# A change to a kernel

A Trainium2 kernel in raw Bass. Each change is traced through the code before it is run; then its result is given, and at the end why.

## The inputs

From the reference program:

~~~python
D_MODEL = 1024
BATCH = 1
SEQ = 512
DEPTH = 2
GRID_W = 64
CTX_LEN = 256
D_FF = 4 * D_MODEL
N_MOD = 6
MLA_HEADS = 8
QK_NOPE = 64
QK_ROPE = 32
QK_DIM = QK_NOPE + QK_ROPE
V_DIM = 64
MLA_WIDTH = MLA_HEADS * V_DIM
Q_LORA = 256
KV_LORA = 128
AXIS_DIM = QK_ROPE // 2
ROPE_THETA = 10000.0
Q_BLOCK = 128
SM_SCALE = 1.0 / math.sqrt(QK_DIM)
CONF_WIDTH = 256
CONF_K = 31
SC_WIDTH = 256
SC_K = 3
MIX_WIDTH = MLA_WIDTH + CONF_WIDTH + SC_WIDTH
Q_END = Q_LORA
KV_START = Q_END
KV_END = KV_START + KV_LORA
ROPE_END = KV_END + QK_ROPE
CONF_END = ROPE_END + 2 * CONF_WIDTH
IN_WIDTH = CONF_END + 3 * SC_WIDTH
EPS = 1e-6
DEPTH_2 = 1
HEAD_DIM = 64
ROPE_DIMS = HEAD_DIM // 4
ROPE_THETA_2 = 500000.0
NORM_EPS = 1e-6
NEG_INF = -1e30
NSA_HEADS = 8
NSA_KV_GROUPS = 2
NSA_Q_PER_KV = NSA_HEADS // NSA_KV_GROUPS
CMP_BLOCK = 32
CMP_STRIDE = 16
CMP_HIDDEN = 256
SLC_BLOCK = 64
SLC_TOPN = 16
FORCE_SCORE = 1e3
WIN = 512
NSA_QBLOCK = 64
DIL_PATTERNS = ((128, 1), (512, 4), (2048, 16))
def setup_inputs(seed=0):
    out = dict(first_inputs(seed))
    for name, value in second_inputs(seed + 1).items():
        if name != "x":
            out[name + "_2"] = value
    return out
def setup_inputs(seed=0):
    import zlib
    import numpy as np
    out = dict(_drawn_inputs(seed))
    spreads = {}
    factors = {'g_q': 4.124,
     'conf_dw_b': 3.534,
     'conf_ln_b': 4.733,
     'norm1_g_2': 4.546,
     'nsa_q_norm_2': 8.0,
     'nsa_k_norm_2': 8.0,
     'cmp_pe_k_2': 6.522,
     'dil_q_norm_2': 8.0,
     'dil_k_norm_2': 8.0,
     'cmp_pe_v_2': 6.922,
     'norm2_g_2': 8.0}
    for name, (base, spread) in spreads.items():
        noise = np.random.default_rng([zlib.crc32(name.encode()), seed]).standard_normal(out[name].shape)
        drawn = base * np.exp(spread * noise) if base else spread * noise
        out[name] = __import__('jax').numpy.asarray(drawn.astype(out[name].dtype))
    for name, factor in factors.items():
        out[name] = (out[name] * factor).astype(out[name].dtype)
    return out
~~~

## The kernel

This version passes the check below. Parts that the changes do not touch are left out, as marked.

~~~python
from contextlib import ExitStack
import numpy as np
import concourse.bass as bass
from concourse import mybir
ALU = mybir.AluOpType
ACT = mybir.ActivationFunctionType
AX = mybir.AxisListType
F32 = mybir.dt.float32
FR = mybir.dt.float32r
U32 = mybir.dt.uint32
EPS = 1e-6
NEG = -1e30
# ... lines 13 to 34 left out
PART_OF = {event: part for part, events in {
# ... lines 36 to 70 left out
class Signal:
    def __init__(self, sem, step):
        self.sem, self.step, self.value, self.at = sem, step, 0, {}
# ... lines 74 to 76 left out
class Engine:
    def __init__(self, k, e):
        self.k, self.e, self.seen, self.recent, self.split_to = k, e, {}, None, -1
    def wait_ge(self, name, key):
        if self.k.counting:
            return
        part = PART_OF.get(name, name)
        s = self.k.signals[part]
        value = s.at[name, key]
        if self.seen.get(part, 0) < value:
            self.seen[part] = value
            self.e.wait_ge(s.sem, value)
    def done(self, name, key, step=1):
        part = PART_OF.get(name, name)
        s = self.k.signals.get(part)
        if s is None:
            s = self.k.signals[part] = Signal(self.k.nc.alloc_semaphore(f"s_{part}"), step)
        s.value += step
        assert self.k.counting or s.at[name, key] == s.value, (name, key)
        s.at[name, key] = s.value
        if step == 1:
            self.recent = (name, key)
        return s.sem, step
    def landed(self, name, key=0):
        return self.done(name, key, 16)
# ... lines 102 to 107 left out
class Ring:
    def __init__(self, bufs):
        self.bufs, self.at = bufs, {}
# ... lines 111 to 113 left out
    def take(self, eng, key, *ends):
        i, before = self.free.pop(0)
        for end in before:
            eng.wait_ge(*end)
        self.at[key] = self.bufs[i]
        if ends:
            self.free.append((i, ends))
        else:
            self.held[key] = i
        return self.bufs[i]
    def give(self, key, *ends):
        self.free.append((self.held.pop(key), ends))
    def of(self, key):
        return self.at.get(key, self.bufs[0])
class Linear:
    def __init__(self, name, nslab, K, ncol, segs, hh, hl, ready, ends, side=1, order=None, lat=None, view=None):
        self.name, self.nslab, self.K, self.ncol, self.hh, self.hl = name, nslab, K, ncol, hh, hl
        self.segs = segs if callable(segs) else lambda c: segs
        self.ready, self.ends, self.side, self.order = ready, ends, side, order or list(range(K))
        self.lat, self.view = lat, view or (lambda buf, kk, z: buf[:, kk, z])
        self.per = ncol // 128
        self.n = nslab * self.per
        self.end = ("chunk", (name, self.n - 1))
    def groups(self):
        c = 0
        while c < self.n:
            g = list(range(c, c + (self.side if c == 0 else 1)))
# ... lines 141 to 146 left out
class Room:
    def __init__(self, nc, at):
        self.nc, self.at = nc, at
    def tensor(self, name, shape, dt=F32):
# ... lines 151 to 153 left out
        t = self.nc.alloc_sbuf_tensor_at(name, shape, dt, offset=self.at)
        self.at += (size + 31) // 32 * 32
        return t
def memory(k, nc, io):
    base = Room(nc, (nc.sbuf_base + 63) // 64 * 64)
    new = base.tensor
    k.X = new("X", [128, 8, 768])
    y_at = base.at
    k.Y = new("Y", [128, 8, 768])
    k.stage = [new(f"stage{i}", [128, SLAB]) for i in range(2)]
    at = base.at
    k.WH = [new(f"WH{i}", [128, SLAB], FR) for i in range(2)]
    k.WL = [new(f"WL{i}", [128, SLAB], FR) for i in range(2)]
    ta_at = base.at
    k.ta = [new(f"TA{i}", [128, 768]) for i in range(2)]
    k.WKV = nc.alloc_sbuf_tensor_at("WKV", [128, 1024], F32, offset=base.at)
# ... lines 170 to 173 left out
    k.ones = new("ones", [128, 128])
# ... lines 175 to 177 left out
    r = Room(nc, base.at)
    new = r.tensor
    k.cols = [new(f"cols{i}", [128, 165]) for i in range(2)]
    k.MODs = [new(f"MODs{i}", [128, 48, 2]) for i in range(2)]
    k.mrow = [new(f"mrow{i}", [128, 256]) for i in range(2)]
# ... lines 183 to 196 stand in the diff
    k.AHm = nc.alloc_sbuf_tensor_at("AHm", [128, 4, 768], FR, offset=r.at)
    k.ALm = nc.alloc_sbuf_tensor_at("ALm", [128, 4, 768], FR, offset=r.at + 12288)
    h = Room(nc, z.at)
    k.HH = h.tensor("HH", [128, 8, 768], FR)
    k.HL = h.tensor("HL", [128, 8, 768], FR)
# ... lines 202 to 212 stand in the diff
    k.MX = new("MX", [128, 2, 64])
    k.ACC = new("ACC", [128, UW - 32])
    k.fold = new("fold", [128, 64])
    s = Room(nc, base.at)
    new = s.tensor
    k.HH2 = new("HH2", [128, 8, 512], FR)
    k.HL2 = new("HL2", [128, 8, 512], FR)
    after_h2 = s.at
    k.cosN = new("cosN", [128, 512])
    k.sinN = new("sinN", [128, 512])
    k.rotN = new("rotN", [128, 128])
    k.bones = new("bones", [128, 128])
    k.ob = [new(f"OB{i}", [128, 512])[:, :] for i in range(2)] + [t[:, 0:512] for t in k.td]
    new = Room(nc, s.at).tensor
# ... lines 227 to 234 left out
    k.cosC = new("cosC", [128, 32])
    k.sinC = new("sinC", [128, 32])
# ... lines 237 to 255 left out
    new = Room(nc, s.at).tensor
# ... lines 257 to 262 left out
    new = Room(nc, s.at).tensor
# ... lines 264 to 268 left out
def peer_memory(k, nc, at, ta_at, y_at, yflat):
    def put(name, shape, offset, dt=F32):
        return nc.alloc_sbuf_tensor_at(name, shape, dt, offset=offset)
    hp_at, lp_at, g_at = at, at + 16384, at + 32768
# ... lines 273 to 278 left out
    new = Room(nc, ga_at + 6144).tensor
# ... lines 280 to 313 left out
    k.ub = [put(f"UB{i}", [128, 1024], o) for i, o in enumerate((y_at, lp_at + 12288, qp3_at, td_at))]
    new = Room(nc, late_at).tensor
# ... lines 316 to 448 left out
        for kk in range(8):
# ... lines 450 to 459 left out
        mm = pe.e.transpose(p[:, 512 + 128 * j:640 + 128 * j], k.mrow[mod_turn(l, s) % 2][:, 128 * j:128 * j + 128], k.ident[:, :])
# ... lines 461 to 470 left out
        before = (l, i - 2) if i >= 2 else (l - 1, i + 22)
# ... lines 472 to 478 left out
def vector_mod_close(k, dve, l, s):
# ... lines 480 to 482 left out
    dve.e.tensor_reduce(m, p[:, 512:768].rearrange("p (c g r) -> p c r g", c=2, g=4)[:, :, 0:2, :], AX.X,
                        ALU.add).then_inc(*dve.done("mod_sum", (l, s)))
    dve.wait_ge("mod_sum", (l, s))
    dve.e.tensor_tensor(
        m, m, k.cols[l][:, o:o + 2].rearrange("p (c v) -> p c v", v=1).broadcast_to([128, 2, 2]),
        ALU.add).then_inc(*dve.done("mod_set", (l, s)))
def vector_scales(k, dve, l, dst, m, g, plus):
    dve.wait_ge("mod_set", (l, 4 * m + 3))
    for v in range(2):
        dve.e.scalar_tensor_tensor(k.AB[:, dst, :, v], k.MODs[l][:, 8 * m:8 * m + 8, v], plus, k.cols[l][:, g:g + 8],
                                   ALU.add, ALU.mult).then_inc(*dve.done("scale", (l, dst, v)))
# ... lines 494 to 504 left out
        for part in parts:
# ... lines 506 to 570 left out
def vector_square_sum(k, dve, name, c, a, b):
    t, before = k.TA.of((name, c)), k.TA.of((name, c - 1))
# ... lines 573 to 575 left out
    dve.e.tensor_tensor(t[:, a:b], t[:, a:b], before[:, a:b], ALU.add).then_inc(*dve.done("sq_sum", (name, c)))
# ... lines 577 to 582 left out
        for (s0, sn) in segs:
# ... lines 584 to 591 left out
    for (s0, sn) in segs:
        mm = pe.e.matmul(p[:, s0:s0 + sn], k.ones[:, :], t[:, s0:s0 + sn], start=(c == 0), stop=(c == n - 1))
# ... lines 594 to 610 left out
def scalar_norm_split(k, act, name, n, segs, shift, hh, *free, between=None):
    for c in range(n):
        if between:
            between(k, act, c)
        for (s0, sn) in segs:
# ... lines 616 to 618 left out
            for end in free:
                act.wait_ge(*end)
# ... lines 621 to 625 left out
def vector_norm_split(k, dve, name, src, segs, scale, shift, hh, hl, *free, between=None):
    def low(c):
        t = k.TD.of((name, c))
        for (s0, sn) in segs:
# ... lines 630 to 632 left out
            for end in free:
                dve.wait_ge(*end)
# ... lines 635 to 645 left out
        for (s0, sn) in segs:
# ... lines 647 to 662 left out
        for (s0, sn) in segs:
# ... lines 664 to 669 left out
    for (s0, sn) in segs:
# ... lines 671 to 685 left out
        t, before = ring.of((kind, y, c)), ring.of((kind, y, c - 1))
# ... lines 687 to 706 left out
def tensor_moment(k, pe, y, l, c, segs):
# ... lines 708 to 710 left out
    for m, o in enumerate(MOMENTS if c > 5 else MOMENTS[0:2]):
# ... lines 712 to 714 left out
        for (s0, sn) in segs:
            v, n, z = which(s0), sn // 4, o + s0 // 4
            gain = [None, k.AB[:, 5, c, v:v + 1], k.AB[:, 3, 7, v:v + 1] if c == 7 else None][m]
            w = k.ones[:, 0:32] if gain is None else gain.broadcast_to([128, 32])
# ... lines 719 to 728 left out
        mm = pe.e.matmul(p[:, 256 * q:256 * q + n], k.ident[:, 32 * q:32 * q + 1].broadcast_to([128, 128]), t[:, o:o + n],
                         start=True, stop=True)
# ... lines 731 to 749 left out
        for (s0, sn) in segs:
# ... lines 751 to 754 left out
def vector_roots(k, dve, names, segs, slab, xx, ss):
# ... lines 756 to 767 left out
    dve.e.scalar_tensor_tensor(u, p[:, MOMENTS[2]:MOMENTS[2] + n], 2.0, u, ALU.mult, ALU.add).then_inc(*dve.done("gains", (y, 1)))
# ... lines 769 to 771 left out
    dve.e.tensor_tensor(ss[:, 0:n], u, xx[:, 0:n], ALU.add).then_inc(*dve.done("summed", y))
# ... lines 773 to 775 left out
def vector_add_norm_split(k, dve, names, slab, segs, gain, scale, shift, hh, hl, *free):
# ... lines 777 to 779 left out
    def low(c):
        u = k.TD.of((x, c))
        for (s0, sn) in segs:
            z = slice(s0, s0 + sn)
            dve.wait_ge("norm_hi", (x, c, s0))
            for end in free:
                dve.wait_ge(*end)
            i = dve.e.scalar_tensor_tensor(hl[:, c, z], u[:, z], shift(c, s0) if shift else 0.0, hh[:, c, z].bitcast(F32),
                                           ALU.add, ALU.subtract)
# ... lines 789 to 793 left out
        for (s0, sn) in segs:
# ... lines 795 to 798 left out
    def added(c):
        dve.wait_ge("norm_t", (y, c, segs[-1][0]))
        dve.e.tensor_tensor(k.X[:, c, a:b], k.X[:, c, a:b], k.TD.of((y, c))[:, a:b], ALU.add).then_inc(
# ... lines 802 to 808 left out
        for (s0, sn) in segs:
# ... lines 810 to 821 left out
def vector_norm_in_place(k, dve, name, src, segs, gain, key):
# ... lines 823 to 825 left out
    for c, s in enumerate(src):
# ... lines 827 to 831 left out
def pool_start(k, pool, io):
    pool.e.dma_start(k.ident[:, :], io["ident"]).then_inc(*pool.landed("ident"))
    pool.e.dma_start(k.ones[:, :], io["ones"]).then_inc(*pool.landed("ones"))
    for i in range(2):
# ... lines 836 to 842 stand in the diff
    dve.e.memset(k.epsc[:, :], EPS).then_inc(*dve.done("eps", 0))
    dve.e.memset(k.csil[:, :], 0.0).then_inc(*dve.done("csil_zeroed", 0))
    dve.wait_ge("eps", 0)
    for name in ("cols0", "cols1", "cols2", "cosM", "sinM", "x_lat", "x_ctx"):
        dve.wait_ge(name, 0)
    dve.wait_ge("ident", 0)
    dve.e.tensor_tensor(k.fold[:, :], k.ident[:, 0:64], k.ident[:, 64:128], ALU.add).then_inc(*dve.done("fold", 0))
# ... lines 850 to 855 left out
def vector_first_pair(k, dve, j):
# ... lines 857 to 860 left out
    for v in range(2):
        op = dve.e.scalar_tensor_tensor(k.AB[:, 0, z, v], k.MODs[0][:, 8 + 2 * j:10 + 2 * j, v], 1.0,
                                        k.cols[0][:, G_PRE + 2 * j:G_PRE + 2 * j + 2], ALU.add, ALU.mult)
# ... lines 864 to 895 left out
    for (s0, sn) in (LAT, CTX):
# ... lines 897 to 909 left out
def tensor_start(k, pe):
    name = ("x", 0)
    pe.wait_ge("ident", 0)
    pe.wait_ge("ones", 0)
    p = k.psum.take(pe, ("stat", name))
    for c in range(8):
        t = k.TD.of(("x_sq", c)) if c % 2 else k.TA.of((name, c))
        pe.wait_ge(*(("x_sq", c) if c % 2 else ("square", (name, c))))
        for (s0, sn) in (LAT, CTX):
            n, z = sn // 4, s0 // 4
            for q in range(4):
                mm = pe.e.matmul(p[32 * q:32 * q + 32, z:z + n], k.ones[:, 0:32], t[:, s0 + n * q:s0 + n * q + n],
# ... lines 922 to 931 left out
        mm = pe.e.matmul(p[:, 256 * q:256 * q + 192], k.ident[:, 32 * q:32 * q + 1].broadcast_to([128, 128]),
                         k.RS.of("xx")[:, 192:384], start=True, stop=True)
# ... lines 934 to 940 left out
    if kk in closed:
        tensor_mod_close(k, pe, 0, closed[kk])
    if kk in begun:
# ... lines 944 to 948 left out
def padded(buf, c, s0, sn):
    o = 16 if s0 == 0 else 16 + 512 + 16
    return buf[:, c, o:o + sn]
def z_event(l, kind):
    return "z_dve" if kind[0] in "ac" else "z_act", (l, kind)
# ... lines 954 to 957 left out
def tensor_z(k, pe, l):
    segs = both(l)
    for c in tensor_linear(k, pe, z_linear(k, l), None, None if l else tensor_first):
        if c == 6:
# ... lines 962 to 972 stand in the diff
    else:
        scalar_norm_split(k, act, ("x", 0), 8, [LAT, CTX], shift_of(k, 0, 0), k.HH, between=scalar_first)
    L = z_linear(k, l)
    for c in scalar_linear(k, act, L):
# ... lines 977 to 981 left out
            g = k.G2.take(act, (l, kind), ("z_dve", (l, Z_KINDS[c + 1])))
        act.wait_ge("chunk", (L.name, c))
# ... lines 984 to 990 stand in the diff
            i = act.e.activation(g[:, a:b], p[:, a:b], ACT.Sigmoid)
        elif kind[0] == "h":
# ... lines 993 to 995 left out
        i.then_inc(*act.done("z_act", (l, kind)))
# ... lines 997 to 999 left out
        if kind == "q1":
            act.wait_ge("z_act", (l, "q1"))
            scalar_square(k, act, ("kvn", l), 0, k.ZKV, 0, 768, k.ZS)
            for j in range(2):
                scalar_square(k, act, ("qn", l), j, k.ZQ[:, j, :], a, b, k.ZS)
        if kind == "g1":
            rows = [(("kvn", l), 128, [LAT, CTX], ("kv_normed", l)), (("qn", l), 256, both(l), ("q_normed", l))]
            for name, D, segs, end in rows:
                scalar_rstd_log(k, act, name, 1 if D == 128 else 2, D, segs, k.psum, end)
            for name, D, segs, end in rows:
                scalar_rstd_root(k, act, name, segs)
def vector_z(k, dve, l):
# ... lines 1012 to 1018 left out
    for i, t in enumerate((k.U, k.CH)):
# ... lines 1020 to 1025 left out
    for c in vector_linear(k, dve, L):
# ... lines 1027 to 1034 left out
        dve.wait_ge("z_act", (l, Z_KINDS[c - 1]))
        dve.wait_ge("zeroed", (l, 1))
        for (s0, sn) in L.segs(c):
            i = dve.e.tensor_tensor(padded(dst, j, s0, sn), p[:, s0:s0 + sn], g[:, s0:s0 + sn], ALU.mult)
        i.then_inc(*dve.done("z_dve", (l, kind)))
        if kind == "a1":
            col, segs = k.cols[l], both(l)
            vector_norm_in_place(k, dve, ("kvn", l), [k.ZKV[:, :]], [LAT, CTX], lambda c: col[:, G_KV + c:G_KV + c + 1],
# ... lines 1043 to 1049 stand in the diff
        units += [(h, 128 * qt, 0, 768) for qt in range(4)]
        if l == 0:
            units += [(h, 512 + 128 * qt, 512, 256) for qt in range(2)]
# ... lines 1053 to 1063 left out
def att_order(l):
    units, behind = att_units(l), att_behind(l)
    per = len(units) // 8
    scored, turned, outs, pairs, head, done = [], [], [], [], [], 0
    yield "head", (0, 0)
    for tt in range(4):
        yield "v", tt
    yield "head", (0, 1)
    yield "v", 4
    yield "v", 5
    yield "head", (0, 2)
    for n, u in enumerate(units + [None, None, None]):
# ... lines 1076 to 1079 left out
            if out % 2 == 1:
                pairs.append(out // 2)
        if u is not None:
# ... lines 1083 to 1089 stand in the diff
            yield "behind", behind.pop(0)
        if ended is not None:
            yield "pair", ended
        if len(scored) > 2 or (u is None and scored):
            yield "turn", scored[0]
            turned.append(scored.pop(0))
        if len(turned) > 1 or (u is None and turned):
            v = turned.pop(0)
# ... lines 1098 to 1117 left out
def att_last(l):
    return 640 if l == 0 else 384
def att_count(l):
    return 6 if l == 0 else 4
def tensor_att(k, pe, l):
# ... lines 1123 to 1125 left out
    for kind, u in att_order(l):
        if kind == "head":
            tensor_head(k, pe, l, *u)
        elif kind == "v":
# ... lines 1130 to 1147 stand in the diff
            pe.wait_ge("p_exp", (l, u))
            for b in range(u[3] // 128):
                mm = pe.e.transpose(p[:, 128 * b:128 * b + 128], pb[:, 128 * b:128 * b + 128], k.ident[:, :])
            mm.then_inc(*pe.done("turned", (l, u)))
        elif kind == "values":
            h, q0, k0, kn = u
            if q0 == 0:
# ... lines 1155 to 1158 left out
            for b in range(nb):
                for half in range(2):
                    t = nb * half + b
                    mm = pe.e.matmul(o[64 * half:64 * half + 64, q0:q0 + 128], k.V[:, k0 // 128 + t, 64 * h:64 * h + 64],
# ... lines 1163 to 1165 left out
            if q0 == att_last(l):
# ... lines 1167 to 1191 left out
        elif u[0] == "center":
            p = k.psum.take(pe, ("center", l), ("centered", (l, 1)))
            pe.wait_ge("conv", (l, 5))
            for (s0, sn) in segs:
                for j in range(2):
                    mm = pe.e.matmul(p[:, s0:s0 + sn], k.ones[:, :], k.Y[:, 4 + j, s0:s0 + sn], start=(j == 0), stop=(j == 1))
# ... lines 1198 to 1202 left out
            k.psum.give(("stat", (u[1], l)), ("rstd_ln", (u[1], l)))
    pe.mark(f"att{l}")
    tensor_stat(k, pe, ("att", l), 3, 4, segs)
# ... lines 1206 to 1216 stand in the diff
        pe.wait_ge("q_normed", l)
# ... lines 1218 to 1231 stand in the diff
    act.wait_ge(*z_linear(k, l).end)
    for kind, u in att_order(l):
        if kind == "v":
            act.wait_ge("v_mm", (l, u))
# ... lines 1236 to 1252 stand in the diff
            pb = k.Pb.take(act, (l, u), ("turned", (l, u)))
            act.wait_ge("row_max", (l, u))
            act.e.activation(pb[:, 0:u[3]], k.psum.of(("s", l, u))[:, 0:u[3]], ACT.Exp, bias=k.MX[:, 0, n:n + 1],
                             accum_out=k.MX[:, 1, n:n + 1]).then_inc(*act.done("p_exp", (l, u)))
        elif kind == "turn":
            ptb = k.PTb.take(act, (l, u), ("values", (l, u)))
            act.wait_ge("turned", (l, u))
# ... lines 1260 to 1282 left out
        elif u[0] == "root":
            end = ("conf_normed", (l, 1)) if u[1] == "conf" else ("branch", (l, int(u[1][2])))
            scalar_rstd(k, act, (u[1], l), 2, 256, segs, k.psum, end)
# ... lines 1286 to 1291 left out
def vector_att(k, dve, l):
# ... lines 1293 to 1297 left out
    dve.wait_ge(*z_linear(k, l).end)
    dve.wait_ge("z_act", (l, "b1"))
    if l == 0:
# ... lines 1301 to 1311 stand in the diff
            dve.e.tensor_reduce(k.MX[:, 0, m:m + 1], k.psum.of(("s", l, u))[:, 0:u[3]], AX.X, ALU.max,
                                negate=True).then_inc(*dve.done("row_max", (l, u)))
        elif kind == "out":
# ... lines 1315 to 1324 left out
        elif u[0] == "tap":
            _, i, j, t = u
            buf, taps, w0 = ((k.U, 31, CW), (k.CH, 3, SW))[i]
            src = buf[:, j, 16 + t - taps // 2:16 + t - taps // 2 + n]
            w = col[:, w0 + taps * j + t:w0 + taps * j + t + 1]
            if t == 0:
                if (i, j) != (0, 0):
                    dve.wait_ge("conv", (l, 3 + 2 * i + j))
                if i == 0:
                    op = dve.e.tensor_scalar(k.ACC[:, 0:n], src, w, col[:, DW_B + j:DW_B + j + 1], ALU.mult, ALU.add)
                else:
                    op = dve.e.tensor_scalar(k.ACC[:, 0:n], src, w, None, ALU.mult)
            else:
                dve.wait_ge("tap", (l, i, j, t - 1))
                op = dve.e.scalar_tensor_tensor(k.ACC[:, 0:n], src, w, k.ACC[:, 0:n], ALU.mult, ALU.add)
# ... lines 1340 to 1350 left out
        elif u[0] == "centered":
            dve.wait_ge("center", l)
            for j in range(2):
                dve.e.scalar_tensor_tensor(k.Y[:, 4 + j, a:b], k.psum.of(("center", l))[:, a:b], -1.0 / 256,
                                           k.Y[:, 4 + j, a:b], ALU.mult, ALU.add).then_inc(*dve.done("centered", (l, j)))
# ... lines 1356 to 1360 left out
                                           ALU.mult, ALU.mult).then_inc(*dve.done("conf_normed", (l, j)))
        elif u[0] == "branch":
            c0 = u[1]
# ... lines 1364 to 1378 stand in the diff
    pool.wait_ge(*z_linear(k, l).end)
    pool.wait_ge("norm_lo", (("x", l), 7))
    pool.e.dma_start(k.WQ[:, :, :], io["w_q_b"][l]).then_inc(*pool.landed(f"wq{l}"))
# ... lines 1382 to 1392 left out
def residual(l, part):
    return (("y", l), ("mlp", l)) if part == 0 else (("ymlp", l), ("x", l + 1))
def x_squares(k, l, part):
    return k.mrow[part] if l else k.ACC
# ... lines 1397 to 1418 left out
def scalar_mix(k, act, l):
# ... lines 1420 to 1423 left out
        for (s0, sn) in segs:
# ... lines 1425 to 1439 left out
    scalar_norm_split(k, act, ("mlp", l), 8, segs, shift_of(k, l, 3), k.HH, L.end)
    def high(g, c):
# ... lines 1442 to 1444 left out
        if g > 0:
            act.wait_ge(*down_linear(k, l, g - 1).end)
        act.e.activation(k.AHm[:, c, a:b], k.TA.of((("up", l, g), c))[:, a:b], ACT.Copy).then_inc(
            *act.done("act_hi", (l, g, c)))
    for g in range(8):
        U = up_linear(k, l, g)
# ... lines 1451 to 1475 left out
def vector_mix(k, dve, l):
# ... lines 1477 to 1483 left out
        for (s0, sn) in segs:
# ... lines 1485 to 1506 left out
    for g in range(8):
        U = up_linear(k, l, g)
        for c in vector_linear(k, dve, U):
# ... lines 1510 to 1515 left out
            if g > 0:
                dve.wait_ge(*down_linear(k, l, g - 1).end)
# ... lines 1518 to 1520 left out
        for c in vector_linear(k, dve, D):
            if g > 0:
                dve.wait_ge("chunk", (D.name, c))
                dve.wait_ge("down0" if g == 1 else "down", (l, g - 1, c))
                dve.e.tensor_tensor(k.Y[:, c, a:b], k.Y[:, c, a:b], k.psum.of((D.name, c))[:, a:b], ALU.add).then_inc(
# ... lines 1526 to 1550 left out
    if key[0] in ("ks", "kw"):
# ... lines 1552 to 1569 left out
    if key[0] in ("ks", "kw"):
        return [(0, 128, (k.KS if key[0] == "ks" else k.KW)[:, :])]
    return [(0, 128, head_rows(k, key))]
def tensor_rope(k, pe, key, step):
    n = 31 if key[0] == "kc" else 512
    if step == 2:
# ... lines 1576 to 1578 left out
        pe.e.matmul(p[:, 0:n], k.bones[:, :], t[:, 0:n], start=True, stop=True).then_inc(*pe.done("bones", key))
    elif step == 3:
        p = k.psn.take(pe, ("rot", key), ("rope_sin", key))
        pe.wait_ge("rope_scaled", key)
        pe.wait_ge("rotN", 0)
        pe.e.matmul(p[:, 0:n], k.rotN[:, :], head_rows(k, key), start=True, stop=True).then_inc(*pe.done("rot2", key))
def scalar_rope_raw(k, act, key, src):
    if key[0] not in ("q", "kc"):
# ... lines 1587 to 1593 left out
def scalar_rope_roots(k, act, keys):
    n = 31 if keys and keys[0][0] == "kc" else 512
    for key in keys:
        r, p = k.RS.take(act, key, ("rope_add", key)), k.psn.of(("bones", key))
        act.wait_ge("bones", key)
        act.e.activation(r[:, 0:n], p[:, 0:n], ACT.Ln, bias=k.epsc[:, 0:1], scale=1.0 / 64).then_inc(*act.done("rope_ln", key))
    for key in keys:
# ... lines 1601 to 1603 left out
def vector_rope2(k, dve, key, step):
    n = 31 if key[0] == "kc" else 512
    cos, sin = (k.cosC[:, 0:31], k.sinC[:, 0:31]) if key[0] == "kc" else (k.cosN[:, :], k.sinN[:, :])
    raw, r = head_rows(k, key), k.RS.of(key)
    if step == 2:
# ... lines 1609 to 1611 left out
        dve.e.scalar_tensor_tensor(raw, raw, head_gain(k, key), r[:, 0:n], ALU.mult, ALU.mult).then_inc(
            *dve.done("rope_scaled", key))
    elif step == 3:
        dve.wait_ge("rot2", key)
        dve.wait_ge("sinC" if key[0] == "kc" else "sinN", 0)
        dve.wait_ge("cosC" if key[0] == "kc" else "cosN", 0)
        dve.e.tensor_tensor(r[:, 0:n], k.psn.of(("rot", key))[:, 0:n], sin, ALU.mult).then_inc(*dve.done("rope_sin", key))
        dve.e.tensor_tensor(raw, raw, cos, ALU.mult).then_inc(*dve.done("rope_cos", key))
# ... lines 1620 to 1633 left out
        for kk in range(8):
# ... lines 1635 to 1648 left out
def pool_heads(k, pool, io):
    pool.wait_ge(*down_linear(k, 1, 7).end)
    pool.e.dma_start(k.cosN[:, :], io["cosN"]).then_inc(*pool.landed("cosN"))
    pool.e.dma_start(k.sinN[:, :], io["sinN"]).then_inc(*pool.landed("sinN"))
    pool.e.dma_start(k.rotN[:, :], io["rotN"]).then_inc(*pool.landed("rotN"))
    pool.e.dma_start(k.bones[:, :], io["bones"]).then_inc(*pool.landed("bones_in"))
    pool.e.dma_start(k.W1, io["cmp_w1"]).then_inc(*pool.landed("cmp_w1"))
    pool.e.dma_start(k.PEt[:, :], io["cmp_pe"]).then_inc(*pool.landed("cmp_pe"))
    pool.e.dma_start(k.cosC[:, :], io["cosC"]).then_inc(*pool.landed("cosC"))
    pool.e.dma_start(k.sinC[:, :], io["sinC"]).then_inc(*pool.landed("sinC"))
# ... lines 1659 to 1814 left out
def nsa_order():
    yield [("block_scores", 0)]
    units = [(qt, c, j) for qt in range(4) for c in range(4) for j in range(2)]
    scored, turned = [], []
# ... lines 1819 to 2010 left out
def vector_nsa(k, dve, piece):
    for kind, u in piece:
        if kind == "block_scores":
# ... lines 2014 to 2024 left out
            dve.e.tensor_tensor(pcv, p[:, 0:256].rearrange("p (h c) -> p h c", h=8)[:, :, 0:31], msk,
                                ALU.add).then_inc(*dve.done("bs_masked", u))
# ... lines 2027 to 2031 left out
            dve.e.tensor_reduce(cst[:, 1, :], pcv, AX.X, ALU.add).then_inc(*dve.done("bs_sum", u))
# ... lines 2033 to 2064 left out
def dil_order():
    scored, turned = [], []
# ... lines 2067 to 2125 left out
def pool_gates(k, pool, io):
# ... lines 2127 to 2129 left out
    for hp in range(2):
        for i in range(6):
            pool.wait_ge(*out_end(d_head(hp, i)))
        for name, i, buf in (("dq", 0, k.QD[hp]), ("dk", 1, k.KD[hp])):
            pool.e.dma_start(buf[:, 0, :], io["dqk"][hp, i, 0]).then_inc(*pool.landed(f"{name}{hp}", 0))
# ... lines 2135 to 2257 left out
def vector_merge(k, dve):
# ... lines 2259 to 2274 left out
    for c in vector_linear(k, dve, nsa_up_linear(k)):
# ... lines 2276 to 2278 left out
        dve.e.scalar_tensor_tensor(gb[:, :], gb[:, :], 1.0, k.psn.of(("up_nsa", c))[:, 0:512], ALU.add, ALU.mult).then_inc(
# ... lines 2280 to 2282 left out
        dve.e.tensor_tensor(k.UP[:, c, :], k.UP[:, c, :], gb[:, :], ALU.add).then_inc(*dve.done("upm", c))
# ... lines 2284 to 2286 left out
    for c in vector_linear(k, dve, o2_linear(k)):
        dve.wait_ge("chunk", ("w_o2", c))
        dve.e.tensor_tensor(k.X[:, c, 0:512], k.X[:, c, 0:512], k.psn.of(("w_o2", c))[:, 0:512], ALU.add).then_inc(
# ... lines 2290 to 2316 left out
def scalar_queries(k, act):
    scalar_rstd(k, act, ("p", 0), 8, 1024, [LAT], k.psn, norm_end(("p", 0), 8, [LAT]))
    for c in range(8):
        act.wait_ge("norm_t", (("p", 0), c, 0))
        act.wait_ge(*o2_linear(k).end)
# ... lines 2322 to 2331 left out
def vector_queries(k, dve):
    def low(c):
        dve.wait_ge("norm_hi", (("p", 0), c, 0))
        dve.wait_ge(*o2_linear(k).end)
        dve.e.scalar_tensor_tensor(
            k.LP[:, :, c, :], k.TD.of((("p", 0), c))[:, 0:512].rearrange("p (b t) -> p b t", b=4), 0.0,
            k.HP[:, :, c, :].bitcast(F32), ALU.add, ALU.subtract).then_inc(*dve.done("norm_lo", (("p", 0), c)))
# ... lines 2339 to 2352 left out
def dealt(n, i):
    at, out = 0.0, []
# ... lines 2355 to 2461 left out
def vector_route(k, dve, pieces):
    for kind, tt, i in pieces:
# ... lines 2464 to 2479 left out
        elif kind == "choose" and 9 <= i <= 16:
            h = i - 9
            if h == 0:
                m1 = k.M1[:, :, :].rearrange("p (h c) k -> p h c k", c=2)
                at = 0
# ... lines 2485 to 2494 left out
        elif kind == "choose" and i == 17:
# ... lines 2496 to 2514 left out
            dve.e.scalar_tensor_tensor(m16, m16, 15.0, m40, ALU.add, ALU.add).then_inc(*dve.done("mask2", tt))
            dve.wait_ge("mask2", tt)
            dve.e.tensor_tensor(k.AB2[:, 0, :], m16, m56, ALU.add).then_inc(*dve.done("mask", tt))
# ... lines 2518 to 2522 left out
            dve.e.tensor_reduce(k.sg[:, 0, :], gv, AX.X, ALU.add).then_inc(*dve.done("g_sum", tt))
# ... lines 2524 to 2539 left out
        elif kind == "choose" and i in (19, 21):
# ... lines 2541 to 2548 left out
            dve.e.tensor_reduce(k.EE[:, c, :], k.CAND[:, :, :, :].rearrange("p h a b -> p (h a) b"), AX.X,
                                ALU.add).then_inc(*dve.done("picked", (tt, c)))
        elif kind == "choose" and i == 22 and tt == SPARSE:
            dve.wait_ge("picked", (tt, 1))
            dve.e.scalar_tensor_tensor(k.ET[:, :], k.EE[:, 0, :], 128.0, k.EE[:, 1, :], ALU.mult, ALU.add).then_inc(
# ... lines 2554 to 2649 left out
def scalar_weigh(k, act, g, c):
    act.wait_ge("w_mul", (g, c))
    if g >= 2:
        act.wait_ge(*p_linear(k, g - 2).end)
# ... lines 2654 to 2659 left out
def vector_weigh_low(k, dve, g, c):
    dve.wait_ge("w_hi", (g, c))
    if g >= 2:
        dve.wait_ge(*p_linear(k, g - 2).end)
# ... lines 2664 to 2716 left out
def vector_rows_out(k, dve, slot):
# ... lines 2718 to 2720 left out
    if slot == step_slot(STEPS - 1) + 2 * BACK + 2:
        dve.wait_ge("rows_back", 0)
        x = k.X[:, :, NDENSE:512]
        dve.e.tensor_tensor(x, x, k.psw.of("back")[:, :].rearrange("p (c t) -> p c t", c=8), ALU.add).then_inc(
# ... lines 2725 to 2740 left out
def vector_late(k, dve):
    for g in range(32):
        L = p_linear(k, g)
        for c in vector_linear(k, dve, L):
            if g > 0:
                dve.wait_ge("chunk", (L.name, c))
                dve.wait_ge("pd0" if g == 1 else "pd", (g - 1, c))
                dve.e.tensor_tensor(k.Y2[:, c, :], k.Y2[:, c, :], k.psn.of((L.name, c))[:, 0:NDENSE], ALU.add).then_inc(
                    *dve.done("pd", (g, c)))
            if g == 31:
                dve.wait_ge("pd", (g, c))
                dve.e.tensor_tensor(k.X[:, c, 0:NDENSE], k.X[:, c, 0:NDENSE], k.Y2[:, c, :], ALU.add).then_inc(
# ... lines 2753 to 2863 left out
def rings(k):
# ... lines 2865 to 2868 left out
    k.psum = ring(k.ps)
    k.psw, k.psn = ring(k.ps[0:2]), ring([p[:, z:z + 512] for p in k.ps[2:4] for z in (0, 512)])
    k.TA, k.TD, k.RS = ring(k.ta), ring(k.td), ring(k.rs)
    k.G2, k.KRr, k.QR = ring(k.g2), ring(k.kr), ring(k.qr)
# ... lines 2873 to 2899 left out
def slabs(w, kc, ncol):
    k, n = w.shape
    w = w.reshape(k // (128 * kc), kc, 128, n // ncol, ncol)
    return np.ascontiguousarray(w.transpose(0, 3, 2, 1, 4)).reshape(k // (128 * kc), n // ncol, 128, kc * ncol)
def columns(v):
    return np.ascontiguousarray(np.asarray(v).reshape(-1, 128).T)
def tables():
    f = np.float32
    t = np.arange(512)
# ... lines 2909 to 2921 stand in the diff
        c, s = np.ones((128, len(pos)), f), np.zeros((128, len(pos)), f)
        for o in (0, 8, 64, 72):
            c[o:o + 8], s[o:o + 8] = np.cos(a).T, np.sin(a).T
        return c, s
    cosN, sinN = rope2(t)
    end = np.arange(31) * 16 + 31
    cc, ss = rope2(end)
    cosC, sinC = np.ones((128, 32), f), np.zeros((128, 32), f)
    cosC[:, 0:31], sinC[:, 0:31] = cc, ss
    rotN = np.zeros((128, 128), f)
    for o in (0, 64):
        for i in range(8):
            rotN[o + 8 + i, o + i] = -1
            rotN[o + i, o + 8 + i] = 1
    bones = np.zeros((128, 128), f)
    bones[:64, :64] = 1
    bones[64:, 64:] = 1
    valid = end[None, :] <= t[:, None]
    cmask = np.zeros((128, 2, 4, 32), f)
    cmask[:, 0, :, 0:31] = np.where(valid, 0, NEG).reshape(4, 128, 31).transpose(1, 0, 2)
    cmask[:, 1, :, 0:31] = valid.reshape(4, 128, 31).transpose(1, 0, 2)
    p = np.arange(128)
    slide = np.where(np.arange(896)[None, :] <= p[:, None] + 384, 0, NEG).astype(f)
    dmask = np.zeros((128, 4, 768), f)
    for a in range(4):
# ... lines 2947 to 2949 left out
        d = p[:, None] - p[None, :]
        dmask[:, a, 512:640] = np.where(d >= 0, 0, NEG)
# ... lines 2952 to 2958 stand in the diff
    f = np.float32
    d = dict(tables())
    rows3 = lambda x: np.ascontiguousarray(x.T.reshape(8, 128, -1).transpose(1, 0, 2))
    d["xT"] = rows3(a["x"][0])
    d["ctxT"] = rows3(a["ctx"][0])
    d["cT"] = np.ascontiguousarray(np.stack([a["c"][0].reshape(8, 128).T, a["c_ctx"].reshape(8, 128).T], -1))
    cols = []
    for l in range(2):
        cw = a["conf_dw_w"][l].reshape(31, 2, 128).transpose(2, 1, 0).reshape(128, 62)
        sw = a["sc_dw_w"][l].reshape(3, 2, 128).transpose(2, 1, 0).reshape(128, 6)
        cols.append(np.concatenate([columns(a[n][l]) for n in ("g_pre_mix", "g_post_mix", "g_pre_mlp", "g_post_mlp", "g_q", "g_kv",
                                                              "conf_dw_b", "conf_ln_g", "conf_ln_b", "g_branch")]
                                   + [cw, sw, columns(a["b_mod"][l])], 1))
    d["cols"] = np.ascontiguousarray(np.stack(cols))
# ... lines 2973 to 2976 left out
    c2 = np.concatenate(c2, 1)
    d["cols2"] = np.ascontiguousarray(np.concatenate([c2, np.zeros((128, 32 - c2.shape[1]), f)], 1))
# ... lines 2979 to 2993 stand in the diff
    for c in range(4):
        order += half(64 * c) + half(64 * (c + 4))
    order += ch(768) + ch(1024)
    order += ch(896) + ch(1152)
    D0 = 1304
    dil = lambda g, kind, hp: ch(D0 + 768 * g + 256 * kind + 128 * hp)
    heads = slabs(w[:, order], 8, 256)[0]
    d["win2"] = heads
    d["gate2"] = slabs(np.concatenate([w[:, 1280:1304], np.zeros((1024, 104), f)], 1), 8, 128)[0, 0]
# ... lines 3003 to 3010 left out
    for j in range(16):
        o += ch(3608 + 128 * j)
# ... lines 3013 to 3020 left out
    d["cmp_w1"] = np.concatenate([a["cmp_w1_k_2"].reshape(32, 64, 256).transpose(1, 0, 2),
                                  a["cmp_w1_v_2"].reshape(32, 64, 256).transpose(1, 0, 2)], 0)
    w2 = [a[n].reshape(2, 128, 64).transpose(1, 0, 2) for n in ("cmp_w2_k_2", "cmp_w2_v_2")]
    d["cmp_w2"] = np.ascontiguousarray(np.stack([np.concatenate([x, x], -1) for x in w2], 1))
    d["cmp_pe"] = np.ascontiguousarray(np.concatenate([a["cmp_pe_k_2"].T, a["cmp_pe_v_2"].T], 0))
    sk = np.zeros((128, 256), f)
    sk[0:64, 0:128], sk[64:128, 128:256] = a["peer_subkeys_2"][0].T, a["peer_subkeys_2"][1].T
    d["subk"] = sk
    d["u2"] = slabs(np.ascontiguousarray(a["peer_u_2"].T), 8, 256)[0]
    d["v2"] = slabs(a["peer_v_2"], 4, 512).reshape(64, 128, 2048)
    d["u_rows"], d["v_rows"] = a["peer_u_2"], a["peer_v_2"]
    return {k: np.ascontiguousarray(v) for k, v in d.items()}
def program(nc, arrays):
    io = {n: nc.dram_tensor(f"in_{n}", v.shape, F32, kind="ExternalInput").ap() for n, v in arrays.items()}
# ... lines 3035 to 3041 left out
def kernel(**inputs):
# ... lines 3043 to 3049 left out
    return np.ascontiguousarray(o.transpose(1, 0, 2).reshape(1024, 512).T).reshape(1, 512, 1024)
~~~

## The check

Each version is built for the chip and then run in the instruction-level simulator with its race detector on. The run must end, and the outputs must be finite and agree with the reference within bounds. A version can fail by a data race, a semaphore race, a deadlock, NaN or inf, wrong values, a read of memory that it has not written, or a refusal by the build. The simulator fills memory that was never written with NaN and refuses most reads of bytes that still belong to an earlier tile.

## Change 1, to the kernel above

~~~diff
--- before.py
+++ after.py
@@ -183,14 +183,13 @@
     k.csil = new("csil", [128, 48])
     k.AB = new("AB", [128, 6, 8, 2])
     k.cT = new("cT", [128, 8, 2])
-    k.rotM = new("rotM", [96, 96])
-    k.cosM = new("cosM", [96, 512])
-    k.sinM = new("sinM", [96, 512])
+    k.cosM = new("cosM", [128, 512])
+    k.sinM = new("sinM", [128, 512])
     z = Room(nc, r.at)
     new = z.tensor
     k.ZQ = new("ZQ", [128, 2, 768])
     k.ZKV = new("ZKV", [128, 768])
-    k.KR = new("KR", [96, 768])
+    k.KR = new("KR", [128, 768])
     k.U = new("U", [128, 2, UW])
     k.CH = new("CH", [128, 2, UW])
     k.g2 = [new(f"G2{i}", [128, 768]) for i in range(2)]
@@ -202,11 +201,12 @@
     homes = [at + 8192, at + 24576] + [y_at + 8192 * i for i in range(3)] + [r.at + 8192 * i for i in range(3)]
     k.first = [nc.alloc_sbuf_tensor_at(f"first{n}", [128, SLAB], F32, offset=o) for n, o in enumerate(homes)]
     new = Room(nc, z.at).tensor
-    k.WQ = new("WQ", [128, 2, 768])
+    k.WQ = new("WQ", [128, 2, 1024])
     k.tda = [new(f"TDa{i}", [96, 512]) for i in range(2)]
     k.V = new("V", [128, 6, 512])
-    k.qr = [new(f"QR{i}", [96, 768]) for i in range(2)]
-    k.kr = [new(f"KRr{i}", [96, 768]) for i in range(2)]
+    k.qr = [new(f"QR{i}", [128, 768]) for i in range(2)]
+    k.kr = [[nc.alloc_sbuf_tensor_at(f"KRr{l}{i}", [96, 768], F32, offset=at + 8192 * l + o) for l in range(2)]
+            for i, o in enumerate((0, 3072, 16384))]
     k.pb = [new("Pb", [128, 768])] + k.g2
     k.ptb = [new(f"PTb{i}", [128, 768]) for i in range(2)]
     k.ot = [new(f"OT{i}", [128, 768]) for i in range(2)]
@@ -836,7 +836,6 @@
         pool.e.dma_start(k.cols[i][:, :], io["cols"][i]).then_inc(*pool.landed(f"cols{i}"))
     pool.e.dma_start(k.cols2[:, :], io["cols2"]).then_inc(*pool.landed("cols2"))
     pool.e.dma_start(k.cT[:, :, :], io["cT"]).then_inc(*pool.landed("cT"))
-    pool.e.dma_start(k.rotM[:, :], io["rotM"]).then_inc(*pool.landed("rotM"))
     pool.e.dma_start(k.cosM[:, :], io["cosM"]).then_inc(*pool.landed("cosM"))
     pool.e.dma_start(k.sinM[:, :], io["sinM"]).then_inc(*pool.landed("sinM"))
 def vector_start(k, dve):
@@ -962,11 +961,6 @@
             tensor_stat(k, pe, ("kvn", l), 0, 1, [LAT, CTX], None, k.ZS)
             for j in range(2):
                 tensor_stat(k, pe, ("qn", l), j, 2, segs, None, k.ZS)
-        if c == 7:
-            p = k.psum.take(pe, ("krot", l), ("rope_s", (l, "k")))
-            pe.wait_ge("z_act", (l, "kr"))
-            pe.wait_ge("rotM", 0)
-            pe.e.matmul(p[0:96, 0:512], k.rotM[:, :], k.KR[:, 0:512], start=True, stop=True).then_inc(*pe.done("rot", (l, "k")))
 def scalar_z(k, act, l):
     if l == 1:
         act.wait_end("layer0", "pe")
@@ -984,7 +978,7 @@
         if kind == "kv":
             i = act.e.activation(k.ZKV[:, a:b], p[:, a:b], ACT.Copy)
         elif kind == "kr":
-            i = act.e.activation(k.KR[:, a:b], p[0:96, a:b], ACT.Copy)
+            i = act.e.activation(k.KR[:, a:b], p[:, a:b], ACT.Copy)
         elif kind[0] == "q":
             i = act.e.activation(k.ZQ[:, int(kind[1]), a:b], p[:, a:b], ACT.Copy)
         elif kind[0] == "g":
@@ -1043,7 +1037,7 @@
                                  ("kv_normed", l))
             vector_norm_in_place(k, dve, ("qn", l), [k.ZQ[:, j, :] for j in range(2)], segs,
                                  lambda c: col[:, G_Q + c:G_Q + c + 1], ("q_normed", l))
-            vector_rope(k, dve, k.KR, ("krot", l), (l, "k"))
+            vector_rope(k, dve, k.KR, ("z_act", (l, "kr")), (l, "k"))
 def att_units(l):
     units = []
     for h in range(8):
@@ -1083,7 +1077,7 @@
             yield "scores", u
             scored.append(u)
             if n % per == per - 4 and u[0] + 1 < 8:
-                head = [(u[0] + 1, part) for part in range(3)]
+                head = [(u[0] + 1, part) for part in range(u[0] % 2 == 0, 3)]
         if head:
             yield "head", head.pop(0)
         if behind:
@@ -1130,18 +1124,16 @@
             p = k.psum.take(pe, ("v", l, u), ("v", (l, u)))
             pe.wait_ge("kv_normed", l)
             pe.wait_ge(f"wkv{l}", 0)
-            pe.e.matmul(p[:, 0:512], k.ZKV[:, 128 * u:128 * u + 128],
-                        k.WKV[:, :].rearrange("p (h a d) -> p h a d", h=8, a=2)[:, :, 1, :],
-                        start=True, stop=True).then_inc(*pe.done("v_mm", (l, u)))
+            pe.e.matmul(p[:, 0:512], k.ZKV[:, 128 * u:128 * u + 128], k.WKV[:, 512:1024], start=True, stop=True).then_inc(*pe.done("v_mm", (l, u)))
         elif kind == "scores":
             h, q0, k0, kn = u
             p = k.psum.take(pe, ("s", l, u), ("p_exp", (l, u)))
-            qb, kb = k.QR.of((l, h)), k.KRr.of((l, h))
+            qb, kb = k.QR.of((l, h)), k.KRr.of((l, h))[l]
             pe.wait_ge("k_head", (l, h))
             pe.wait_ge("kr_copy", l)
             pe.wait_ge("roped", (l, h))
             for (s0, sn) in ([LAT, CTX] if kn == 768 else [(0, 256)]):
-                mm = pe.e.matmul(p[:, s0:s0 + sn], qb[:, q0:q0 + 128], kb[:, k0 + s0:k0 + s0 + sn], start=True, stop=True)
+                mm = pe.e.matmul(p[:, s0:s0 + sn], qb[0:96, q0:q0 + 128], kb[:, k0 + s0:k0 + s0 + sn], start=True, stop=True)
             mm.then_inc(*pe.done("scores", (l, u)))
         elif kind == "turn":
             p, pb = k.psum.take(pe, ("t", l, u), ("p_turned", (l, u))), k.Pb.of((l, u))
@@ -1206,11 +1198,11 @@
 def tensor_head(k, pe, l, h, part):
     segs = both(l)
     if part == 0:
-        p = k.psum.take(pe, ("kh", l, h), ("k_head", (l, h)))
+        p = k.psum.take(pe, ("kh", l, h), ("k_head", (l, h + 1)))
         pe.wait_ge("kv_normed", l)
         pe.wait_ge(f"wkv{l}", 0)
         for (s0, sn) in (LAT, CTX):
-            mm = pe.e.matmul(p[:, s0:s0 + sn], k.WKV[:, 128 * h:128 * h + 128], k.ZKV[:, s0:s0 + sn], start=True, stop=True)
+            mm = pe.e.matmul(p[:, s0:s0 + sn], k.WKV[:, 64 * h:64 * h + 128], k.ZKV[:, s0:s0 + sn], start=True, stop=True)
         mm.then_inc(*pe.done("k_mm", (l, h)))
     elif part == 1:
         p = k.psum.take(pe, ("qh", l, h), ("q_head", (l, h)))
@@ -1218,14 +1210,9 @@
         pe.wait_ge(f"wq{l}", 0)
         for (s0, sn) in segs:
             for kk in range(2):
-                mm = pe.e.matmul(p[0:96, s0:s0 + sn], k.WQ[:, kk, 96 * h:96 * h + 96], k.ZQ[:, kk, s0:s0 + sn],
+                mm = pe.e.matmul(p[:, s0:s0 + sn], k.WQ[:, kk, 128 * h:128 * h + 128], k.ZQ[:, kk, s0:s0 + sn],
                                  start=(kk == 0), stop=(kk == 1))
         mm.then_inc(*pe.done("q_mm", (l, h)))
-    else:
-        p = k.psum.take(pe, ("rot", l, h), ("rope_s", (l, h)))
-        pe.wait_ge("q_head", (l, h))
-        pe.e.matmul(p[0:96, 0:512], k.rotM[:, :], k.QR.of((l, h))[:, 0:512], start=True,
-                    stop=True).then_inc(*pe.done("rot", (l, h)))
 def scalar_att(k, act, l):
     segs = both(l)
     a, b = span(segs)
@@ -1236,17 +1223,17 @@
             act.e.activation(k.V[:, u, :], k.psum.of(("v", l, u))[:, 0:512], ACT.Copy).then_inc(*act.done("v", (l, u)))
         elif kind == "head":
             h, part = u
-            end = ("scores", (l, (h, att_last(l)) + ((512, 256) if l == 0 else (0, 768))))
+            end = lambda h: ("scores", (l, (h, att_last(l)) + ((512, 256) if l == 0 else (0, 768))))
             if part == 0:
-                kb = k.KRr.take(act, (l, h), end)
-                act.wait_ge("kr_copy", l)
-                act.wait_ge("k_mm", (l, h))
-                act.e.activation(kb[0:64, :], k.psum.of(("kh", l, h))[0:64, 0:768],
-                                 ACT.Copy).then_inc(*act.done("k_head", (l, h)))
+                for j in range(2):
+                    kb = k.KRr.take(act, (l, h + j), end(h + j))[l]
+                    act.wait_ge("k_mm", (l, h))
+                    act.e.activation(kb[0:64, :], k.psum.of(("kh", l, h))[64 * j:64 * j + 64, 0:768],
+                                     ACT.Copy).then_inc(*act.done("k_head", (l, h + j)))
             elif part == 1:
-                qb = k.QR.take(act, (l, h), end)
+                qb = k.QR.take(act, (l, h), end(h))
                 act.wait_ge("q_mm", (l, h))
-                act.e.activation(qb[:, a:b], k.psum.of(("qh", l, h))[0:96, a:b], ACT.Copy,
+                act.e.activation(qb[:, a:b], k.psum.of(("qh", l, h))[:, a:b], ACT.Copy,
                                  scale=SM).then_inc(*act.done("q_head", (l, h)))
         elif kind == "scores":
             n = att_count(l) * u[0] + u[1] // 128
@@ -1301,11 +1288,11 @@
         vector_mod_close(k, dve, 0, 21)
     dve.wait_ge("roped", (l, "k"))
     for buf in k.kr:
-        i = dve.e.tensor_copy(buf[64:96, :], k.KR[64:96, :])
+        i = dve.e.tensor_copy(buf[l][64:96, :], k.KR[64:96, :])
     i.then_inc(*dve.done("kr_copy", l))
     for kind, u in att_order(l):
         if kind == "head" and u[1] == 2:
-            vector_rope(k, dve, k.QR.of((l, u[0])), ("rot", l, u[0]), (l, u[0]))
+            vector_rope(k, dve, k.QR.of((l, u[0])), ("q_head", (l, u[0])), (l, u[0]))
         elif kind == "scores":
             m = att_count(l) * u[0] + u[1] // 128
             dve.wait_ge("scores", (l, u))
@@ -1364,15 +1351,15 @@
             vector_norm_in_place(k, dve, (f"br{c0}", l), [k.Y[:, c0 + j, :] for j in range(2)], segs, gain(G_BR + c0),
                                  ("branch", (l, c0)))
     dve.mark(f"att{l}")
-def vector_rope(k, dve, buf, place, key):
+def vector_rope(k, dve, buf, raw, key):
     t = (k.TD if key[1] == "k" else k.TDa).take(dve, ("rope", key), ("roped", key))
-    dve.wait_ge("rot", key)
-    dve.e.tensor_tensor(t[0:96, 0:512], k.psum.of(place)[0:96, 0:512], k.sinM[:, :], ALU.mult).then_inc(
-        *dve.done("rope_s", key))
-    dve.e.tensor_tensor(buf[:, 0:512], buf[:, 0:512], k.cosM[:, :], ALU.mult).then_inc(*dve.done("rope_c", key))
+    t, rope, turned = t[64:96, 0:512], buf[64:96, 0:512], buf[96:128, 0:512]
+    dve.wait_ge(*raw)
+    dve.e.tensor_tensor(t, turned, k.sinM[96:128, :], ALU.mult).then_inc(*dve.done("rope_s", key))
+    dve.e.tensor_tensor(rope, rope, k.cosM[64:96, :], ALU.mult).then_inc(*dve.done("rope_c", key))
     dve.wait_ge("rope_s", key)
     dve.wait_ge("rope_c", key)
-    dve.e.tensor_tensor(buf[:, 0:512], buf[:, 0:512], t[0:96, 0:512], ALU.add).then_inc(*dve.done("roped", key))
+    dve.e.tensor_tensor(rope, rope, t, ALU.add).then_inc(*dve.done("roped", key))
 def pool_att(k, pool, io, l):
     pool.wait_ge("roped", (l, "k"))
     pool.e.dma_start(k.WKV[:, :], io["w_kv_b"][l]).then_inc(*pool.landed(f"wkv{l}"))
@@ -2909,13 +2896,10 @@
     inv = (f(1.0) / (f(10000.0) ** (np.arange(0, 16, 2, dtype=f) / f(16)))).astype(f)
     ar, ac = (t // 64).astype(f)[:, None] * inv, (t % 64).astype(f)[:, None] * inv
     ang = np.concatenate([ar, ar, ac, ac], -1).astype(f)
-    cosM, sinM = np.ones((96, 512), f), np.zeros((96, 512), f)
-    cosM[64:], sinM[64:] = np.cos(ang).T, np.sin(ang).T
-    rotM = np.zeros((96, 96), f)
-    for o in (64, 80):
-        for i in range(8):
-            rotM[o + 8 + i, o + i] = -1
-            rotM[o + i, o + 8 + i] = 1
+    cosM, sinM = np.zeros((128, 512), f), np.zeros((128, 512), f)
+    cosM[64:96], sinM[96:128] = np.cos(ang).T, np.sin(ang).T
+    for o in (96, 112):
+        sinM[o:o + 8] *= -1
     inv2 = (f(500000.0) ** (-(np.arange(8, dtype=f) * f(2.0) / f(16)))).astype(f)
     def rope2(pos):
         a = (pos.astype(f)[:, None] * inv2[None, :]).astype(f)
@@ -2952,7 +2936,7 @@
         dmask[:, a, 640:768] = np.where((d >= 0) & (d % 4 == 0), 0, NEG)
     begins = [0, 16, 24, 32, 40, 44, 48, 52, 56, 58, 60, 62, 64, 66, 68, 70]
     iota = np.tile(np.concatenate([np.arange(128), begins]).astype(f), (128, 1))
-    return dict(cosM=cosM, sinM=sinM, rotM=rotM, cosN=cosN, sinN=sinN, cosC=cosC, sinC=sinC, rotN=rotN, bones=bones,
+    return dict(cosM=cosM, sinM=sinM, cosN=cosN, sinN=sinN, cosC=cosC, sinC=sinC, rotN=rotN, bones=bones,
                 cmask=cmask, slide=slide, dmask=dmask, iota=iota, ident=np.eye(128, dtype=f), ones=np.ones((128, 128), f))
 def lay_out(a):
     a = {k: np.asarray(v) for k, v in a.items()}
@@ -2979,15 +2963,17 @@
     d["w_mod"] = np.stack([slabs(a["w_mod"][l], 8, 256)[0] for l in range(2)])
     w = a["w_in"]
     ch = lambda s: list(range(s, s + 128))
-    order = (ch(256) + list(range(320, 416)) + list(range(320, 352)) + ch(0) + ch(128)
+    turned = [o + (i + 8) % 16 for o in (0, 16) for i in range(16)]
+    order = (ch(256) + list(range(320, 416)) + [384 + i for i in turned] + ch(0) + ch(128)
              + ch(672) + ch(416) + ch(800) + ch(544)
              + ch(1440) + ch(1184) + ch(1568) + ch(1312) + ch(928) + ch(1056))
     d["w_in"] = np.stack([slabs(w[l][:, order], 8, 256)[0] for l in range(2)])
     d["w_o"] = np.stack([slabs(a["w_o"][l], 8, 256)[0] for l in range(2)])
     d["w1"] = np.stack([slabs(a["w_mlp_in"][l], 8, 256)[0] for l in range(2)])
     d["w2"] = np.stack([slabs(a["w_mlp_out"][l], 4, 512).reshape(16, 128, 2048) for l in range(2)])
-    d["w_q_b"] = np.ascontiguousarray(a["w_q_b"].reshape(2, 2, 128, 768).transpose(0, 2, 1, 3))
-    d["w_kv_b"] = a["w_kv_b"]
+    heads = [96 * h + i for h in range(8) for i in list(range(96)) + [64 + i for i in turned]]
+    d["w_q_b"] = a["w_q_b"][:, :, heads].reshape(2, 2, 128, 1024).transpose(0, 2, 1, 3)
+    d["w_kv_b"] = a["w_kv_b"].reshape(2, 128, 8, 2, 64).transpose(0, 1, 3, 2, 4).reshape(2, 128, 1024)
     w = a["w_in_2"]
     half = lambda s: list(range(s, s + 64))
     order = half(512) + half(640) + half(576) + half(704)
~~~

### Trace

1. Hunks in order.
 - memory, first: `rotM` goes; `cosM`, `sinM` and `KR` go from 96 to 128 partitions.
 - memory, second: `WQ` goes from 768 to 1024 columns, `qr` to 128 partitions. `kr` leaves the room and becomes three slots of two tensors at `at + 8192 * l + o`.
 - pool_start and tensor_z: the `rotM` load and the `krot` matmul go.
 - scalar_z: `kr` is copied on 128 partitions. vector_z: rope waits on `z_act`.
 - att_units/att_order: odd heads skip part 0.
 - tensor_att: `WKV[:, 512:1024]`, `kb[...][l]`, `qb[0:96]`.
 - tensor_head: one K matmul per two heads; Q over 128 rows; the rot matmul goes.
 - scalar_att: two K copies from one PSUM tile. vector_att: `buf[l][64:96]`.
 - vector_rope: works on partitions 64:96 and 96:128.
 - tables and lay_out: signed `sinM`, permuted columns.

2. Rope values. The old `rotM` gave rot[i] = -x[i+8] and rot[8+i] = x[i] in each group of 16. The new column list takes `(i + 8) % 16`, so rows 96..127 hold x[i+8] for i<8 and x[i-8] after. `sinM[o:o + 8] *= -1` for o = 96 and 112 negates the first eight of each group. The result is the same rotation. Rows 64..95 of `cosM` carry cosine, and rows 0..63 are no longer multiplied, where the old factor was one.

3. Rope operands. The first op reads `buf[96:128]` and `sinM[96:128]`, both starting in quadrant 3, and writes `t[64:96]`. The second reads 64:96 twice, the third 64:96 twice. The Trainium skill's Vector engine page asks that two SBUF inputs start in the same quadrant, which holds. The third op waits on `rope_s` and `rope_c`. `cosM` and `sinM` were awaited by DVE in `vector_start`.

4. Projection layouts. `w_kv_b` becomes (part, head, 64): K in columns 0..511, V in 512..1023. For h = 0, 2, 4, 6 the slice `64 * h:64 * h + 128` ends at 128, 256, 384, 512. Rows 0:64 are head h and rows 64:128 head h+1, as `64 * j:64 * j + 64` reads them. `w_q_b` has 8*128 = 1024 columns, matching `WQ`.

5. Head schedule. `range(u[0] % 2 == 0, 3)` starts at 1 when u[0] is even, so heads 1, 3, 5, 7 skip part 0, while head 0's part 0 prepares 0 and 1. The PSUM tile is freed by `("k_head", (l, h + 1))`, the second copy. Both closes are consistent.

6. The K ring. Slots: heads 0, 1, 2, then 3 in slot 0. At heads 2/3, issued during head 1, the take for head 3 waits on head 0's last scores, already issued. At 4/5, during head 3, the waits are on heads 1 and 2. At 6/7, during head 5, they are on 3 and 4. Does that deadlock? No: each awaited score precedes in PE's list.

7. Where the K slots lie. `WH` and `WL` are 8192-byte slabs: WH0 at `at`, WH1 at +8192, WL0 at +16384, WL1 at +24576. Layer 0 uses WH0 twice (0 and 3072, end 6144) and WL0; layer 1 uses WH1 and WL1. Both writers first wait on `z_linear(k, l).end`. Layer 0's input linear has 14 chunks, 7 slabs; slab 6 has even parity. Layer 0's later slabs (4 + 16 + 16) and layer 1's 7 input slabs bring layer 1's last input slab to odd parity. That agrees with `8192 * l`. How far the next linear is split ahead is in lines left out, so no finding here.

8. `kr_copy` was dropped from Activation's waits. Activation writes rows 0:64, DVE rows 64:96, disjoint; PE waits on both `k_head` and `kr_copy`. It closes.

9. Space in the room at `z.at`, in bytes per partition. Before: WQ 6144, TDa 4096, V 12288, QR 6144, KRr 6144, Pb 3072, PTb 6144, OT 6144, total 50176. `HH` and `HL` start at the same `z.at`, 24576 each, and end at 49152. So `MX` began at 50176, `ACC` at 50688 and `fold` after it: all beyond `HL`.
 After: WQ 8192, TDa 4096, V 12288, QR 6144, Pb 3072, PTb 6144, OT 6144, total 46080. `MX` covers 46080..46592 and `ACC` starts at 46592. The padded width, 16 + 512 + 16 + 256 + 16 = 816 by `padded` with one trailing pad, makes `ACC` about 784 words, ending near 49728. `fold` starts there, still past 49152. The room shrank, but `MX` and most of `ACC` slid into `HL`: chunk 7 of `HL` is 46080..49152.

10. Does the overlap matter for `fold`? It is written in `vector_start` and stays beyond 49152. No.

11. Does it matter for `MX`, and for `ACC` as tap accumulator? Both are used in attention after `z_linear(k, l).end`, when the input's `HL` is spent. No.

12. Does `ACC` have another life? `x_squares` reads `return k.mrow[part] if l else k.ACC`. In layer 0 it is the buffer of the residual's squares, for part 0 (`("y", l), ("mlp", l)`) and part 1 (`("ymlp", l), ("x", l + 1)`). `vector_roots` takes `xx` and `ss` and computes `ss[:, 0:n] = u + xx[:, 0:n]` with n about 192: the squared norm of X after the add, from the squares before it. Those 192 columns are bytes 46592..47360, inside `HL` chunk 7, columns 128..319.

13. Is `HL` written or read between the fill and the read of that `ACC`? In `vector_add_norm_split`, `low(c)` writes `hl[:, c, z]` for c up to 7 after the roots. The MLP's split input stays in `HH`/`HL` through the `up_linear` groups, g = 0..7. Part 1's squares are those of X after part 0's add. If kept from part 0's sum, `low(7)` writes the small low halves over them; if filled during the MLP, they overwrite low halves that PE still reads. Only a fill after the last up matmul would escape. The filling lines are left out. Still, a dedicated choice of `ACC` in layer 0, formerly outside `HL`, fits a value carried across an `HL` use.

14. Kind of failure. In the kept case, `low(7)` follows `norm_hi`, which follows the roots, and part 1's read comes on DVE much later, after other waits. The accesses are ordered, so a race report is not forced. The sum then lacks |X|², the next norm's scale is too large, and layer 1's input is finite but wrong. A negative u would send a square root's input below zero and might give NaN; that depends on the gates. A fill during the MLP from an unordered engine would be a race.

15. Remaining places. `rotM`'s wait, load and table entry go together. The residual rows 96:128 of `KR` and `QR` are written by the 128-row copies before rope reads them (`z_act`, `q_head`). No fault found.

16. Weighing. Rotation, head order, ring and layouts close. The fault is the slide of `ACC` by 4096 bytes onto `HL` chunk 7, while layer 0 stores the residual's squares there. The forecast is finite wrong values, with a race or NaN as lesser possibilities and a pass only if the unseen fill falls outside every `HL` life.

Verdict before the run: it gives wrong values (chance of passing: 27 in 100).

### Result

The version failed with a data race.

~~~text
RaceCondition: Single-core race (core 0)
WRITE(HL_90) without proper synchronization with prior op WRITE(ACC_117) which is DVE instruction #291, but this WRITE is only synchronized with DVE instructions through #290.
Prior Instruction I-24682 : DVE TensorCopy wait:S[s_normed]>=29 out=[dt.float32@ACC_117_set:[[784, 128], [1, 192]]] in=[dt.float32@TD1_61_set+256:[[768, 128], [1, 192]]]  update:S[s_normed]++1
Current Instruction I-24696 : DVE TensorTensor wait:S[s_mix_evicted]>=17 out=[dt.float32r@HL_90_set+5376:[[6144, 128], [1, 512]]] in=[dt.float32@Y_50_set+5376:[[6144, 128], [1, 512]], dt.float32@HH_89_set+5376:[[6144, 128], [1, 512]]] op=AluOpType.subtract 
~~~

## Trying a fix

Steps 9 and 12 found it: `ACC_117` now lies in `HL` chunk 7, and `HL_90_set+5376` is 7 * 768. DVE's 192-column TensorCopy #291 meets an unsynchronized subtract; even ordered, the squares would be lost. `MX`, `ACC` and `fold` need room past `HL`.

~~~diff
--- before.py
+++ after.py
@@ -211,4 +211,5 @@
     k.ptb = [new(f"PTb{i}", [128, 768]) for i in range(2)]
     k.ot = [new(f"OT{i}", [128, 768]) for i in range(2)]
+    new = Room(nc, h.at).tensor
     k.MX = new("MX", [128, 2, 64])
     k.ACC = new("ACC", [128, UW - 32])
~~~

`h.at` is the end of `HL`, 49152 bytes past `z.at`, while the attention buffers end at 46080, so `MX`, `ACC` and `fold` overlap neither. They start 1024 bytes nearer `z.at` than in the kernel before the change, so space suffices. What the first fault may still hide is layer 1: the K slots in `WH1` and `WL1`, whose parity rests partly on lines left out, and later reuse of the moved addresses. A pass is likely. Chance of passing: 84 in 100.

The patched version passed the check.

The run confirms that starting `MX`, `ACC` and `fold` at `h.at` removes the reported race, and it shows no second fault in the simulator; the patched version was not run on a chip. It is a cure: the shared bytes are gone, and no wait is added. All three K slots stay in the weight buffers. Given up are 3072 bytes that the attention room now leaves empty, 46080..49152; `HL` chunk 7 still uses them. "`MX`, `ACC` and `fold` need room past `HL`" is wider than the message, which names `ACC` alone; `fold` already lay past `HL`. That the copy holds the squares, and that they are read after the subtract, is inferred from `x_squares` and `vector_roots`: the lines that issue the copy and pass `ACC` on to be read are left out.

## Why change 1 failed

The rule that decides the case: a Vector engine write must be synchronized with a prior write to the same bytes, also when both are instructions in the Vector engine's queue. It comes from the race message, and the Vector engine page of the Trainium skill likewise says the DRAIN is no data-visibility fence. Before the change the disjoint buffers made a wait unnecessary there. A chip would likely be harmed in either order, since one value overwrites the other (not run).

The trace in hindsight. Steps 9 and 12 reached the overlap correctly. Step 14 chose the wrong failure: "The accesses are ordered, so a race report is not forced." For that it tested only `low(7)` of `vector_add_norm_split`, which is a `scalar_tensor_tensor`. Its one race case, a fill "from an unordered engine", passed over two DVE instructions with no wait between them that covers the first, which is the reported pair. The reported write is a `TensorTensor` subtract of `Y` and `HH`, likely the split of the mix input.

Step 13, which wrote "Only a fill after the last up matmul would escape", was incomplete: it followed only part 1's squares through the MLP's use of `HL` and left out that earlier use.

What would have shown the race first is the code's own scheme: `Engine.wait_ge` waits only for events that a line names. The accesses to `ACC` and `HL` were written for disjoint buffers, so a wait between them could exist only by accident.

To carry over. When a change adds, removes or resizes buffers in a hand-placed room, recompute the offset of every later buffer against every other room that can reach its bytes. For a new overlap under explicit semaphores, expect a race first, even between two Vector instructions, unless a wait or an explicit drain orders the pair.
